# A change to a kernel

A Trainium2 kernel in raw Bass. Each change is traced through the code before it is run; then its result is given, and at the end why.

## The inputs

From the reference program:

~~~python
D_MODEL = 1024
BATCH = 1
SEQ = 1024
DEPTH = 2
DEC_BATCH = 8
DEC_SEQ = 8
PAST_LEN = 8192
PAGE_SIZE = 128
N_MIXERS = 2
N_ATT_LAYERS = (DEPTH + 1) // 2
N_DN_LAYERS = DEPTH // 2
EPS = 1e-6
N_HEADS = 8
HEAD_DIM = D_MODEL // N_HEADS
N_KV_HEADS = 2
GROUP = N_HEADS // N_KV_HEADS
ATT_WIDTH = N_HEADS * HEAD_DIM
IDX_HEADS = 8
IDX_DIM = 64
TOPK_MAX = 256
Q_BLOCK = 128
ATT_SIZES = (ATT_WIDTH, N_KV_HEADS * HEAD_DIM, N_KV_HEADS * HEAD_DIM, IDX_HEADS * IDX_DIM, IDX_DIM, IDX_HEADS, ATT_WIDTH)
ATT_IN = 2 * ATT_WIDTH + 2 * N_KV_HEADS * HEAD_DIM + IDX_HEADS * IDX_DIM + IDX_DIM + IDX_HEADS
DN_HEADS = 8
DN_DK = 128
DN_DV = 128
DN_WIDTH = DN_HEADS * DN_DV
CONV_W = 4
CONV_DIM = 2 * DN_HEADS * DN_DK + DN_WIDTH
CHUNK = 64
DN_IN = CONV_DIM + DN_WIDTH + 2 * DN_HEADS
kernel_name = 'dsa_gated_deltanet_hybrid_step'
_drawn_inputs = setup_inputs
def setup_inputs(seed: int = 0) -> dict:
    key = jax.random.key(seed)
    ks = jax.random.split(key, 24)
    n_pages = PAST_LEN // PAGE_SIZE
    n_pool = (5 * DEC_BATCH * n_pages) // 4
    def nrm(k, shape, scale=1.0):
        return scale * jax.random.normal(k, shape, jnp.float32)
    page_table = jax.random.permutation(ks[7], n_pool)[: DEC_BATCH * n_pages].reshape(DEC_BATCH, n_pages).astype(jnp.int32)
    dt = jnp.exp(jax.random.uniform(ks[20], (N_DN_LAYERS, DN_HEADS), jnp.float32, np.log(1e-3), np.log(1e-1)))
    return {
        'x_prompt': nrm(ks[0], (BATCH, SEQ, D_MODEL)),
        'x_sample': nrm(ks[1], (DEC_BATCH, DEC_SEQ, D_MODEL)),
        'cache_k': nrm(ks[2], (n_pool, PAGE_SIZE, N_ATT_LAYERS, N_KV_HEADS, HEAD_DIM)),
        'cache_v': nrm(ks[3], (n_pool, PAGE_SIZE, N_ATT_LAYERS, N_KV_HEADS, HEAD_DIM)),
        'cache_idx_k': nrm(ks[4], (n_pool, PAGE_SIZE, N_ATT_LAYERS, IDX_DIM)),
        'state_dn_S': nrm(ks[5], (DEC_BATCH, N_DN_LAYERS, DN_HEADS, DN_DK, DN_DV), 0.1),
        'state_dn_conv': nrm(ks[6], (DEC_BATCH, N_DN_LAYERS, CONV_W - 1, CONV_DIM)),
        'page_table': page_table,
        'att_norm': 1.0 + nrm(ks[8], (N_ATT_LAYERS, D_MODEL), 0.05),
        'att_w_in': nrm(ks[9], (N_ATT_LAYERS, D_MODEL, ATT_IN), D_MODEL ** -0.5),
        'att_q_gain': 1.0 + nrm(ks[10], (N_ATT_LAYERS, HEAD_DIM), 0.05),
        'att_k_gain': 1.0 + nrm(ks[11], (N_ATT_LAYERS, HEAD_DIM), 0.05),
        'att_ik_gain': 1.0 + nrm(ks[12], (N_ATT_LAYERS, IDX_DIM), 0.05),
        'att_w_out': nrm(ks[13], (N_ATT_LAYERS, ATT_WIDTH, D_MODEL), ATT_WIDTH ** -0.5),
        'dn_norm': 1.0 + nrm(ks[14], (N_DN_LAYERS, D_MODEL), 0.05),
        'dn_w_in': nrm(ks[15], (N_DN_LAYERS, D_MODEL, DN_IN), D_MODEL ** -0.5),
        'dn_conv_w': nrm(ks[16], (N_DN_LAYERS, CONV_W, CONV_DIM), CONV_W ** -0.5),
        'dn_A_log': jnp.log(jax.random.uniform(ks[17], (N_DN_LAYERS, DN_HEADS), jnp.float32, 1.0, 16.0)),
        'dn_dt_bias': dt + jnp.log(-jnp.expm1(-dt)),
        'dn_o_gain': 1.0 + nrm(ks[18], (N_DN_LAYERS, DN_DV), 0.05),
        'dn_w_out': nrm(ks[19], (N_DN_LAYERS, DN_WIDTH, D_MODEL), DN_WIDTH ** -0.5),
    }
def setup_inputs(seed=0):
    import zlib
    import numpy as np
    out = dict(_drawn_inputs(seed))
    spreads = {}
    factors = {'att_q_gain': 8.0}
    for name, (base, spread) in spreads.items():
        noise = np.random.default_rng([zlib.crc32(name.encode()), seed]).standard_normal(out[name].shape)
        drawn = base * np.exp(spread * noise) if base else spread * noise
        out[name] = __import__('jax').numpy.asarray(drawn.astype(out[name].dtype))
    for name, factor in factors.items():
        out[name] = (out[name] * factor).astype(out[name].dtype)
    return out
~~~

## The kernel

This version passes the check below. Parts that the changes do not touch are left out, as marked.

~~~python
from contextlib import ExitStack
import numpy as np
import concourse.bass as bass
from concourse import mybir
F32 = mybir.dt.float32
I32 = mybir.dt.int32
U32 = mybir.dt.uint32
ALU = mybir.AluOpType
ACT = mybir.ActivationFunctionType
AX = mybir.AxisListType
P = 128
DM = 1024
KT = DM // P
SEQ = 1024
NT = SEQ // P + 1
ROWS = NT * P
DB, DS = 8, 8
# ... lines 18 to 22 left out
H, G, HD = 8, 2, 128
# ... lines 24 to 27 left out
NB = SEQ // P
# ... lines 29 to 36 left out
GROUPS = ((2, 3), (4, 5, 6, 7))
SEARCH = [(group, k) for group in GROUPS for k in range(32 + len(group))]
# ... lines 39 to 45 stand in the diff
SEQ_ORDER = (0, 1, 4, 5, 2, 3, 6, 7)
NGI = PAST // (KEYS * P)
RING = 8
FRONT = {"tri": "c_tri", "blk": "c_blk", "m1c": "c_m1", "m2c": "c_m2", "lev": "c_lev", "bsel": "c_bsel", "i16": "c_i16", "b16": "c_b16"}
def cols(n):
    return slice(0, NS) if n == 0 else slice(NS + (n - 1) * P, NS + n * P)
def rows(n):
    return slice(0, NS if n == 0 else P)
# ... lines 54 to 63 left out
    def link(ins):
        n[0] += 1
        ins.then_inc(sem, 1)
        eng.wait_ge(sem, n[0])
# ... lines 68 to 73 left out
def prompt_topk(keep, junk, dve, link):
    def block(i):
        return keep["key_mask"][:, KM[i]:KM[i + 1]]
    cnt, rej, cand, room = (keep[k] for k in ("bs_cnt", "bs_rej", "bs_cand", "bs_room"))
# ... lines 78 to 89 left out
    def bit(group, k):
# ... lines 91 to 95 left out
        else:
# ... lines 97 to 99 left out
            nxt = 1 << (b - 1) if b else 0
# ... lines 101 to 122 left out
        self.keep, self.group, self.junk, self.sums, self.late, self.limit, self.nxt = keep, group, junk, sums, late, limit, nxt
# ... lines 124 to 165 left out
    d, keep = env["dram"], env["keep"]
# ... lines 167 to 170 left out
        def sb(name, shape, dt=F32):
            return ctx.enter_context(nc.sbuf_tensor(name, shape, dt))
        def sem(name):
            return new_sem(nc, env, "ix_" + name)
# ... lines 175 to 200 left out
        ident, xnT, ikT, iw_nat, key_mask = (keep[k] for k in ("ident", "xnT", "ikT", "iw_nat", "key_mask"))
# ... lines 202 to 206 left out
        xg_ok, ssx_ok, rsx_ok, tp_done, tp_evac = (sem(s) for s in ("xg_ok", "ssx_ok", "rsx_ok", "tp_done", "tp_evac"))
# ... lines 208 to 528 left out
    rows = d["cache_idx_k"].rearrange("n (j r) l e -> (n j) (r l e)", r=KEYS)
# ... lines 530 to 535 left out
    d, keep = env["dram"], env["keep"]
# ... lines 537 to 541 left out
        def sb(name, shape, dt=F32):
            return ctx.enter_context(nc.sbuf_tensor(name, shape, dt))
        def sem(name):
            return new_sem(nc, env, name)
# ... lines 546 to 673 left out
def head_project(nc, env, between):
    d, keep = env["dram"], env["keep"]
    m, NC, ACC = NT, 5, 6
    QK = (H + G) * HD
    with ExitStack() as ctx:
        def sb(name, shape, dt=F32):
            return ctx.enter_context(nc.sbuf_tensor(name, shape, dt))
        def sem(name):
            return new_sem(nc, env, "hp_" + name)
        wo = keep["wo"][:].rearrange("p h n -> p (h n)")
# ... lines 684 to 697 left out
        sums, late, limit, nxt = (sb(k, [P, 4]) for k in ("sign_sums", "too_high", "sign_limit", "next_float"))
        tpb = ctx.enter_context(nc.psum_tensor("tpb", [P, 2, 4, P], F32))
        acc = ctx.enter_context(nc.psum_tensor("acc", [P, ACC, 512], F32))
        ident, xnT, wa, kT, kTn, v_nat, rsx = (keep[k] for k in ("ident", "xnT", "w_kvq", "kT", "kT_new", "v_nat", "rsx"))
        wa_in, wb_in = env["wa_in"], [sem(f"wb_in{c}") for c in range(3)]
        const_in, gains_ok, pool_chain, qsc_ok = sem("const_in"), sem("gains_ok"), sem("pool_chain"), sem("qsc_ok")
        tp_done, tp_evac, mm_done, raw_ok, ssh_ok, rsh_ok, acc_rd, nat_ok = (
            sem(s) for s in ("tp_done", "tp_evac", "mm_done", "raw_ok", "ssh_ok", "rsh_ok", "acc_rd", "nat_ok"))
# ... lines 706 to 714 left out
        at = {q: k for k, q in enumerate(seq)}
# ... lines 716 to 797 left out
            def bank(n, c):
                k = at[n, c]
                if k >= ACC:
                    before = seq[k - ACC]
                    if before in raw_at:
                        pe.wait_ge(raw_ok, raw_at[before])
                    else:
                        pe.wait_ge(acc_rd, gate_at[before])
                return k
# ... lines 807 to 965 left out
        def _(dve):
            toplink = env["topk_chain"]["link"]
            topk, first = prompt_topk(keep, junk, dve, toplink), TOPK_IN["heads"][0]
# ... lines 969 to 1006 left out
def selection_homes(home):
    rows, at = {}, 4224
# ... lines 1009 to 1012 left out
        rows[name] = v if dt is F32 else v.bitcast(dt)
        at += width
    return rows
def extraction(env, sem):
    keep = env["keep"]
    scores, top_v, top_i = keep["scores"], keep["top_v"], keep["top_i"]
    state = {}
    def run(dve, first, last):
        link = state.setdefault("link", chain(dve, sem))
        for n in range(first, last):
# ... lines 1023 to 1026 left out
            elif n % 3 == 1:
# ... lines 1028 to 1031 left out
def prompt_attend(nc, env, between):
    d, keep = env["dram"], env["keep"]
# ... lines 1034 to 1040 stand in the diff
            return ctx.enter_context(nc.sbuf_tensor(name, shape, dt))
        def sem(name):
            return new_sem(nc, env, name)
        q, gate, x, og = (keep["first_blk"][k] for k in ("q", "gate", "x", "og"))
        lm = sb("lm", [P, LR, SEQ])
        nmx = sb("nmx_blk", [P, H])
# ... lines 1047 to 1053 stand in the diff
        nxt, ss, rss = keep["dn_ahead"], keep["dn_ss"], keep["dn_rs"]
        mhalf = sb("mhalf_pa", [P, 1])
        x1_in, ss_ok, rs_ok, xn_ok = [env["stores"]["dx_in0"], env["stores"]["dx_in1"]], *(env["stores"][k] for k in ("dss_ok", "drs_ok", "dxn_ok"))
        heads_out = [env["stores"][f"st{u}"] for u in range(2)]
        gx_in = sem("gx_in")
        half_ok = sem("half_pa")
        once = env["stores"]["pa_once"]
        q_in = [env["first_blk"][0], env["first_blk"][3]]
        g_in, xb_in = ([env["first_blk"][k], sem(t)] for k, t in ((1, "g_in1"), (2, "xb_in1")))
# ... lines 1063 to 1068 stand in the diff
        o_done = sem("ob_done")
        o_taken = sem("ob_taken")
        og_ok, og_last, ri_ok = sem("og_ok"), sem("og_last"), sem("ri_ok")
        pch = sem("pool_chain_pa")
        LAST_HALF = 2 * NB - 1
        y_out = [env["stores"][f"y1_out{u}"] for u in range(2)]
        dv = sem("dve_chain_pa")
        uses = [("l", 0), ("l", 1)]
        turns = []
        for s in range(NH + 1):
            i, h = divmod(s, H)
            if s + 2 < NH:
# ... lines 1081 to 1088 stand in the diff
        tp_at, n = {}, 0
        for t in turns:
            tp_at[t] = n
# ... lines 1092 to 1097 stand in the diff
        @block.sync
        def _(sp):
            def rows(i):
                return slice((i + 1) * P, (i + 2) * P)
            def load_q(i):
                sp.dma_start(q[:, i % 2, :, :].rearrange("p a b -> p (a b)"), d["qT_d"][rows(i), :]).then_inc(q_in[i % 2], 16)
            def load_gate(i):
                sp.dma_start(gate[:, i % 2, :], d["gate_d"][rows(i), :]).then_inc(g_in[i % 2], 16)
            def load_x(i):
                sp.dma_start(x[:, i % 2, :], d["x_all"][rows(i), :]).then_inc(xb_in[i % 2], 16)
            for rows_out, tile in env["last_heads"]:
                sp.dma_start(rows_out, tile).then_inc(heads_out[0], 16)
            sp.wait_ge(heads_out[0], 16 * (4 * (NT // 2) + 1))
            sp.wait_ge(heads_out[1], 16 * 4 * (NT // 2))
            load_gate(1)
            load_x(1)
            for i in range(NB):
                if i + 2 < NB:
                    sp.wait_ge(ring_done, at["l", i * H + H - 1] + 1)
# ... lines 1117 to 1142 stand in the diff
                v = og[:, i % 2, 512 * u:512 * (u + 1)]
                if u == 0:
                    pool.wait_ge(g_in[i % 2], 16 * (i // 2 + 1))
                pool.wait_ge(o_taken, 4 * k + 4)
# ... lines 1147 to 1150 left out
            def rms(t):
# ... lines 1152 to 1162 stand in the diff
                n = at[u]
                if n >= 2:
                    kind, k = uses[n - 2]
                    pe.wait_ge(lm_ok if kind == "l" else y_ok, k + 1)
                return ring[:, n % 2, :]
            def logits(hc):
# ... lines 1169 to 1171 left out
                dst = claim(("l", hc))
# ... lines 1173 to 1176 left out
            def turn(t, src, count):
                for n in range(0, count, 4):
                    b = tp_at[t] + n // 4
                    if b >= 2:
                        pe.wait_ge(tp_evac, b - 1)
# ... lines 1182 to 1187 left out
            def weigh(hc):
                g = hc % H // GRP
# ... lines 1190 to 1195 stand in the diff
                ins.then_inc(o_done, 1)
            def turn_out(i):
                pe.wait_ge(og_ok, min(2 * (i + 1), LAST_HALF))
# ... lines 1199 to 1213 stand in the diff
                i, h = divmod(hc, H)
                if hc + 2 < NH:
# ... lines 1216 to 1229 stand in the diff
                h, w = hc % H, tiles(hc) * P
# ... lines 1231 to 1233 left out
            def evac(t, count, dst):
                for n in range(0, count, 4):
                    b, m = tp_at[t] + n // 4, min(4, count - n)
                    act.wait_ge(tp_done, b + 1)
                    out, src = dst[:, n:n + m, :].rearrange("p a b -> p (a b)"), tpb[:, b % 2, 0:m, :].rearrange("p a b -> p (a b)")
# ... lines 1239 to 1247 stand in the diff
                if i >= 2 and h == 0:
                    act.wait_ge(tp_done, turned(("og", i - 2)))
                act.copy(og[:, i % 2, h * HD:(h + 1) * HD], ops[:, hc % 2, 0:HD]).then_inc(o_taken, 1)
            exps(0)
            for hc in range(NH):
                i, h = divmod(hc, H)
                if i >= 1 and h == OG_AT:
                    out_turned(i - 1)
                if hc + 1 < NH:
                    exps(hc + 1)
                if i == SQUARE_AT and h in (6, 7):
                    t = h - 6
                    act.wait_ge(x1_in[t], 16)
                    if t == 1:
                        act.wait_ge(ss_ok, 1)
# ... lines 1263 to 1271 stand in the diff
            link = chain(dve, dv)
            def masked(hc):
                i, h = divmod(hc, H)
                w = tiles(hc) * P
                dve.wait_ge(ring_done, at["l", hc] + 1)
                if hc >= LR:
                    dve.wait_ge(tp_done, turned(("p", hc - LR)))
                if hc >= H:
                    dve.wait_ge(exp_ok, hc - H + 1)
                dve.tensor_tensor_reduce(lm[:, hc % LR, 0:w], ring[:, at["l", hc] % 2, 0:w], key_mask[:, KM[i]:KM[i] + w],
# ... lines 1282 to 1288 left out
            def normed(hc):
                i, h = divmod(hc, H)
                if hc == 4 * LAST_HALF:
                    dve.wait_ge(og_ok, LAST_HALF - 1)
                    dve.wait_ge(g_in[i % 2], 16 * (i // 2 + 1))
                dve.wait_ge(exp_ok, hc + 1)
                link(dve.reciprocal(ri[:, h:h + 1], rs[:, h:h + 1]))
# ... lines 1296 to 1316 stand in the diff
                    normed(hc - 2)
                elif hc >= 2 and (hc - 2) % 4 == 3:
                    inverse((hc - 2) // 4)
                if i == NORM_AT and h in (6, 7):
                    t = h - 6
# ... lines 1322 to 1332 stand in the diff
        for n, (key, reader) in enumerate(uses):
            seen[id(reader)] = seen.get(id(reader), 0) + 1
            self.at[key], self.turn[key] = n, seen[id(reader)]
    def slot(self, key):
        return self.at[key] % self.size
    def claim(self, pe, key):
        n = self.at[key]
        if n >= self.size:
            before, reader = self.uses[n - self.size]
            pe.wait_ge(reader, self.turn[before])
        return n % self.size
    def filled(self, key):
        return self.at[key] + 1
KR, EARLY_KEYS = 8, 4
# ... lines 1347 to 1349 left out
def gather_keys_of(pool, env, j):
    keep = env["keep"]
    rows = keep["scores"][:, 0:512 * KR].rearrange("p (r c e) -> p r c e", c=2, e=256)
# ... lines 1353 to 1357 left out
def dn_inputs(nc, env, between):
    d, keep = env["dram"], env["keep"]
# ... lines 1360 to 1362 left out
    with ExitStack() as ctx:
        def sb(name, shape, dt=F32):
            return ctx.enter_context(nc.sbuf_tensor(name, shape, dt))
        def sem(name):
            return new_sem(nc, env, name)
        wz_rest = keep["home"][:, 0:KT * 528].rearrange("p (k n) -> p k n", k=KT)
        baT = sb("ba_turned", [P, 2 * P])
        ahead = keep["dn_ahead"]
# ... lines 1371 to 1379 left out
        acc = ctx.enter_context(nc.psum_tensor("acc_dn", [P, 6, 512], F32))
        ba, al, dtb, w_ch, cw_n = (keep[k] for k in ("ba", "a_log", "dt_bias", "w_ch", "conv_w_nat"))
        junk = w_ch[:, WR, :, :].rearrange("p k n -> p (k n)")
        once = sem("dn_once")
        wz_in = [env["stores"]["wz_in0"], sem("wz_in1"), sem("wz_in2")]
        x_in = [env["stores"]["dx_in0"], env["stores"]["dx_in1"], sem("dx_in2")]
        y_out = [env["stores"][f"y1_out{u}"] for u in range(2)]
        ss_ok, rs_ok, xn_ok = (env["stores"][k] for k in ("dss_ok", "drs_ok", "dxn_ok"))
        tp_done, tp_evac = sem("dtp_done"), sem("dtp_evac")
# ... lines 1389 to 1392 left out
        prod, sa_ok, sb_ok, t_ok, p1_ok, p5_ok, u1_ok, u2_ok, c22_ok, c12_ok, c21_ok = (
            sem("dz_" + k) for k in ("prod", "sa_ok", "sb_ok", "t_ok", "p1_ok", "p5_ok", "u1_ok", "u2_ok", "c22_ok", "c12_ok", "c21_ok"))
        st = [env["stores"][f"z_out{u}"] for u in range(2)]
        PAIRS, PRODUCTS = NB // 2, 7
        half1, half2 = slice(0, 4), slice(4, 8)
        w0, w1 = keep["w_z0"][:], wz_rest[:, :, 0:512]
        b11, b12, b21, b22 = w0[:, half1, :], w1[:, half1, :], w0[:, half2, :], w1[:, half2, :]
        T1, T2, T3, T4 = (keep["w_kvq"][:].rearrange("p k n -> p (k n)")[:, 2048 * k:2048 * (k + 1)].rearrange("p (k n) -> p k n", k=4) for k in range(4))
        room = keep["w_out_s"][:].rearrange("p h n -> p (h n)")
        S1, S2, S3, S4 = (room[:, 512 * k:512 * (k + 1)].rearrange("p (k n) -> p k n", k=4) for k in range(4))
        p1, p5, u1, u2 = (room[:, 2048 + 512 * k:2048 + 512 * (k + 1)] for k in range(4))
        def made(p, r):
            return PRODUCTS * (p - 1) + r + 1
        def gated(n):
            return 2 * n + 2 if n < 2 else 4 * (n // 2) + 3 + n % 2
        def bank(p, k):
            return acc[:, 3 * ((p - 1) % 2) + k, :]
# ... lines 1410 to 1416 left out
        def _(sp):
            def rows(n):
                return slice((n + 1) * P, (n + 2) * P)
            def load(n):
                sp.wait_ge(y_out[n % 2], 16 * (n // 2 + 1))
                sp.dma_start(x[n % XR], d["y1_d"][rows(n), :]).then_inc(x_in[n % XR], 16)
            def load_w(c):
# ... lines 1424 to 1430 stand in the diff
            sp.dma_start(go[:], d["dn_o_gain"][0:1, :].partition_broadcast(P)).then_inc(once, 16)
            sp.dma_start(al[:], d["dn_A_log"][0:1, :].partition_broadcast(P)).then_inc(once, 16)
            sp.dma_start(dtb[:], d["dn_dt_bias"][0:1, :].partition_broadcast(P)).then_inc(once, 16)
# ... lines 1434 to 1436 left out
            def store(n):
                sp.wait_ge(gz_ok, n + 1)
                sp.dma_start(d["z_d"][rows(n), :], gz[:, n % 2, :]).then_inc(st[n % 2], 16)
# ... lines 1440 to 1487 left out
        def _(pe):
# ... lines 1489 to 1502 left out
            def product(dst, left, right, first, last):
                for k in range(4):
                    ins = pe.matmul(dst, left[:, k, :], right[:, k, :], start=(first and k == 0), stop=(last and k == 3), skip_group_check=True)
                ins.then_inc(prod, 1)
# ... lines 1507 to 1565 left out
            def evac(n):
                for u in range(2):
                    act.wait_ge(tp_done, 2 * n + u + 1)
                    act.copy(xT[:, 4 * u:4 * u + 4, n * P:(n + 1) * P], tpb[:, u, :, :]).then_inc(tp_evac, 1)
# ... lines 1570 to 1621 left out
        def _(dve):
# ... lines 1623 to 1648 left out
            def sums_a(p):
# ... lines 1650 to 1654 left out
                link(dve.tensor_tensor(S1, tokens(n + 1, half1), tokens(n + 1, half2), ALU.add))
                dve.tensor_tensor(S2, S1, tokens(n, half1), ALU.subtract).then_inc(sa_ok, 1)
            def sums_b(p):
                n = 2 * p
                if p >= 2:
                    dve.wait_ge(prod, made(p - 1, 5))
                dve.wait_ge(sa_ok, p)
                dve.tensor_tensor(S3, tokens(n, half1), tokens(n + 1, half1), ALU.subtract)
                dve.tensor_tensor(S4, tokens(n, half2), S2, ALU.subtract).then_inc(sb_ok, 1)
# ... lines 1664 to 1670 stand in the diff
                dve.tensor_tensor(T4, T2, b21, ALU.subtract).then_inc(t_ok, 1)
                dve.wait_ge(t_ok, 1)
            def part1(p):
                dve.wait_ge(p1_ok, p)
                if p >= 2:
                    dve.wait_ge(c12_ok, p - 1)
                dve.tensor_tensor(u1, p1, bank(p, 1), ALU.add).then_inc(u1_ok, 1)
            def part2(p):
# ... lines 1679 to 1687 left out
            def out12(p):
                dve.wait_ge(prod, made(p, 5))
                dve.wait_ge(u1_ok, p)
                dve.tensor_tensor(th[:, 0, 512:1024], u1, bank(p, 2), ALU.add).then_inc(c12_ok, 1)
            def out21(p):
                dve.wait_ge(prod, made(p, 6))
                dve.tensor_tensor(th[:, 1, 0:512], u2, bank(p, 0), ALU.subtract).then_inc(c21_ok, 1)
# ... lines 1695 to 1745 left out
        ins = dve.tensor_scalar(found[:, g, :], sel["pg2"], float(n), sel["ptf"][:, n:n + 1], ALU.is_equal, ALU.mult)
# ... lines 1747 to 1753 left out
def conv_attend(nc, env, between):
    d, keep = env["dram"], env["keep"]
    ident, xT, kTn, cw, og = (keep[k] for k in ("ident", "xT", "kT_new", "conv_w", "og_s"))
# ... lines 1757 to 1759 left out
    NCH = CONV // P
# ... lines 1761 to 1769 left out
    PAIRS = NCH // 2
    PRODUCTS = 7
# ... lines 1772 to 1784 left out
    def made(i, r):
        return PRODUCTS * (i - 1) + r + 1
    with ExitStack() as ctx:
        def sb(name, shape, dt=F32):
            return ctx.enter_context(nc.sbuf_tensor(name, shape, dt))
        def sem(name):
            return new_sem(nc, env, name)
# ... lines 1792 to 1795 left out
        sums = sb("weight_sums", [P, 4, 4, P])
# ... lines 1797 to 1823 left out
        wo = [keep["w_out_s"][:], keep["scores"][:, 0:H * 512].rearrange("p (h n) -> p h n", h=H)]
# ... lines 1825 to 1835 left out
        acc2 = ctx.enter_context(nc.psum_tensor("acc_ch2", [P, 512], F32))
        bank = (acc[:, 0, :], acc[:, 1, :], acc2[:])
# ... lines 1838 to 1843 left out
        half1, half2 = slice(0, 4), slice(4, 8)
        b11, b21, b22 = xT[:, half1, 0:512], xT[:, half2, 0:512], xT[:, half2, 512:1024]
        t1x, t2x, t3x = keep["w_out_s"][:, half1, :], keep["w_out_s"][:, half2, :], xT[:, half1, 512:1024]
        S1, S2, S3, S4 = (sums[:, k, :, :] for k in range(4))
        w_in, cw_in = env["w_ch_in"] + [sem("w_ch3_in")], env["cw_in"]
        prod, p1_ok, p5_ok, c11_ok, s12_ok, s34_ok, t_ok, u1_ok, u2_ok, c22_ok, c12_ok, c21_ok = (
            sem("st_" + s) for s in ("prod", "p1_ok", "p5_ok", "c11_ok", "s12_ok", "s34_ok", "t_ok", "u1_ok", "u2_ok", "c22_ok", "c12_ok", "c21_ok"))
# ... lines 1851 to 2028 left out
            def product(i, r, dst, left, right, first, last):
                for k in range(4):
                    ins = pe.matmul(dst, left[:, k, :], right[:, k, :], start=(first and k == 0), stop=(last and k == 3), skip_group_check=True)
                ins.then_inc(prod, 1)
                beside(pair_point(i, r))
# ... lines 2034 to 2109 left out
            def out11(i):
                act.wait_ge(prod, made(i, 3))
                act.wait_ge(conv_ok, 2 * i - 1)
                act.copy(xp[:, 0, 3:3 + 512], bank[0]).then_inc(c11_ok, 1)
# ... lines 2114 to 2220 left out
            def part1(i):
                dve.wait_ge(p1_ok, i)
                if i >= 2:
                    dve.wait_ge(c12_ok, i - 1)
                dve.tensor_tensor(u1[:], p1[:], bank[1], ALU.add).then_inc(u1_ok, 1)
            def part2(i):
                dve.wait_ge(prod, made(i, 4))
                if i >= 2:
                    dve.wait_ge(c21_ok, i - 1)
                dve.tensor_tensor(u2[:], p1[:], bank[1], ALU.add).then_inc(u2_ok, 1)
            def out22(i):
                dve.wait_ge(p5_ok, i)
                dve.wait_ge(u2_ok, i)
                dve.wait_ge(tail_ok, 2 * i)
                dve.wait_ge(conv_ok, 2 * i)
                dve.tensor_tensor(xp[:, 1, 3 + 512:], u2[:], p5[:], ALU.add).then_inc(c22_ok, 1)
            def out12(i):
                dve.wait_ge(prod, made(i, 5))
                dve.wait_ge(u1_ok, i)
                dve.wait_ge(tail_ok, 2 * i - 1)
                dve.wait_ge(conv_ok, 2 * i - 1)
                dve.tensor_tensor(xp[:, 0, 3 + 512:], u1[:], bank[2], ALU.add).then_inc(c12_ok, 1)
            def out21(i):
                dve.wait_ge(prod, made(i, 6))
                dve.tensor_tensor(xp[:, 1, 3:3 + 512], u2[:], bank[0], ALU.subtract).then_inc(c21_ok, 1)
# ... lines 2246 to 2297 left out
            def gated(t):
                dve.wait_ge(ot_done, t + 1)
                for g in range(G):
                    hh = slice(g * GRP, (g + 1) * GRP)
                    ins = dve.tensor_tensor(og[:, hh, t * QT:(t + 1) * QT], lgt[:, g * HD:(g + 1) * HD].rearrange("p (q h) -> p h q", h=H)[:, hh, :],
                                            gT[g][:, :, t * QT:(t + 1) * QT], ALU.mult)
                ins.then_inc(o_ok, 1)
# ... lines 2305 to 2371 left out
def dn_sample(nc, env):
    d, keep = env["dram"], env["keep"]
    ident, cw = keep["ident"], keep["conv_w"]
    NCH = CONV // P
# ... lines 2376 to 2380 left out
    with ExitStack() as ctx:
        def sb(name, shape, dt=F32):
            return ctx.enter_context(nc.sbuf_tensor(name, shape, dt))
        def sem(name):
            return new_sem(nc, env, "sm_" + name)
# ... lines 2386 to 2414 left out
        acc = ctx.enter_context(nc.psum_tensor("acc_s", [P, 2, 512], F32))
        cbp = ctx.enter_context(nc.psum_tensor("cb_ps", [P, 2, 512], F32))
        beta, g = keep["beta"], keep["g"]
        once = sem("once")
# ... lines 2419 to 2603 left out
            def gated(n):
                cs = slice(n * CG, (n + 1) * CG)
                dve.wait_ge(tanh_ok, n + 1)
                dve.scalar_tensor_tensor(y[:, cs, :], thc[:, cs, :], 1.0, y[:, cs, :], ALU.add, ALU.mult).then_inc(silu_ok, 1)
# ... lines 2608 to 2639 left out
def dn_scan(nc, env):
    d, keep = env["dram"], env["keep"]
# ... lines 2642 to 2644 left out
    with ExitStack() as ctx:
        def sb(name, shape, dt=F32):
            return ctx.enter_context(nc.sbuf_tensor(name, shape, dt))
        def sem(name):
            return new_sem(nc, env, "sc_" + name)
        wo = keep["home"][:].rearrange("p (h n) -> p h n", h=H)
# ... lines 2651 to 2665 left out
        LN = H * NB
# ... lines 2667 to 2669 left out
        prod = sb("blk_prod", [LN, 512])
# ... lines 2671 to 2691 left out
        ogT = sb("ogT_dn", [P, H, P])
# ... lines 2693 to 2701 left out
        PA = ctx.enter_context(nc.psum_tensor("PA", [P, 4, 512], F32))
        PB = ctx.enter_context(nc.psum_tensor("PB", [P, 3, 512], F32))
        PY = ctx.enter_context(nc.psum_tensor("PY", [P, 512], F32))
# ... lines 2705 to 2725 left out
        PAIRS = DB // 2
# ... lines 2727 to 3122 left out
            def turned(n):
                for r in range(2):
                    rb.claim(pe, ("oT", n, r))
                    pe.wait_ge(og_ok if r else half_ok, n + 1)
                    for h in range(HG):
                        ins = pe.transpose(b4(("oT", n, r))[:, h, :], o[:, HG * r + h, :], ident[:])
                    ins.then_inc(fb, 1)
# ... lines 3130 to 3345 left out
            def turned(n):
                for r in range(2):
                    if n == NT - 1:
                        act.wait_ge(fa, ra.filled(("oT", n, r)))
                        act.copy(ogT[:, hs(r), :], a4(("oT", n, r))).then_inc(a_act, 1)
                        continue
                    act.wait_ge(fb, rb.filled(("oT", n, r)))
                    act.copy(ogT[:, hs(r), :], b4(("oT", n, r))).then_inc(b_act, 1)
# ... lines 3354 to 3568 left out
            def sums(n):
                for r in range(2):
                    dve.wait_ge(fb, rb.filled(("oi", n, r)))
                    if n == 0:
                        dve.wait_ge(qs_ok, r + 1)
                    else:
                        dve.wait_ge(b_act, rb.turn["qS", n, r])
                    dve.tensor_tensor(o[:, hs(r), :], b4(("oi", n, r)), qs[:, hs(r), :], ALU.add).then_inc(b_dve, 1)
# ... lines 3577 to 3683 left out
    q, hh = p // 8, p % 8
# ... lines 3685 to 3700 left out
def build(nc, d):
    with ExitStack() as ctx:
        def sb(name, shape, dt=F32, c=ctx):
            return c.enter_context(nc.sbuf_tensor(name, shape, dt))
        keep = {"ident": sb("ident", [P, P]), "beta": sb("beta", [P, NT, H]), "g": sb("g", [P, NT, H])}
        stores = {k: ctx.enter_context(nc.semaphore(k)) for k in (
            "st0", "st1", "ik_out0", "ik_out1", "ik_out2", "iwl_out", "pa_once", "wz_in0", "dx_in0", "dx_in1", "dss_ok", "drs_ok", "dxn_ok", "wo_s_in0", "wo_s_in1", "xs_in", "dg_in", "ws_in0", "ws_in1", "ws_in2", "ys_done", "front_in", "q1_in", "gy1_in", "ss_in", "nbs_out", "extract", "y1_out0", "y1_out1", "z_out0", "z_out1",
            "qkv_out0", "qkv_out1", "qkv_out2", "qkv_out3", "qkv_out4", "qkv_out5", "nb_out", "y2_out0", "y2_out1", "s_out")}
        env = {"dram": d, "keep": keep, "stores": stores, "sems": []}
# ... lines 3710 to 3712 left out
            keep[name] = late.enter_context(nc.sbuf_tensor(name, shape, dt, side="right"))
# ... lines 3714 to 3738 left out
            keep["wo"] = sb("w_out_att", [P, H, DM], F32, att)
# ... lines 3740 to 3742 left out
                keep[name] = ahead_rows.enter_context(nc.sbuf_tensor(name, shape, F32, side="right"))
# ... lines 3744 to 3753 left out
        ring = keep["S_s"][:].rearrange("p a b -> p (a b)")
# ... lines 3755 to 3784 left out
    ins = {k: v for k, v in a.items() if k not in ("x_sample", "x_prompt")}
# ... lines 3786 to 3810 left out
~~~

## The check

Each version is built for the chip and then run in the instruction-level simulator with its race detector on. The run must end, and the outputs must be finite and agree with the reference within bounds. A version can fail by a data race, a semaphore race, a deadlock, NaN or inf, wrong values, a read of memory that it has not written, or a refusal by the build. The simulator fills memory that was never written with NaN and refuses most reads of bytes that still belong to an earlier tile.

## Change 1, to the kernel above

~~~diff
--- before.py
+++ after.py
@@ -39,7 +39,7 @@
 TOPK_IN = {"index": (0, 3), "index_late": (3, 6), "sample_scores": (6, 40), "heads": (34 + 32, len(SEARCH))}
 SIGN_FROM = 40 - 34
 NX = 3 * TOPK // 8
-NX_P, NX_B = 55, 93
+NX_P, NX_L, NX_B = 55, 91, 93
 NX_C = 0
 WR = 3
 KEYS, RPG = 16, 8
@@ -1034,7 +1034,10 @@
     ident, kT, v_nat, key_mask, wo = (keep[k] for k in ("ident", "kT", "v_nat", "key_mask", "wo"))
     NH = NB * H
     LR = 3
-    OG_AT, Y_AT, RES_AT = 3, 4, 5
+    OG_AT, Y_AT = 3, 6
+    PAIRS = NB // 2
+    ORDER = ("11", "S2", "S1", "12", "S3", "S4", "22")
+    LAST_ORDER = ("11", "12", "S2", "S1", "S3", "S4", "22")
     SQUARE_AT, NORM_AT = 3, 6
     with ExitStack() as ctx:
         def sb(name, shape, dt=F32):
@@ -1047,7 +1050,14 @@
         rs = sb("rs_blk", [P, H])
         ri = sb("ri_blk", [P, H])
         pT = sb("pT_blk", [P, 2, NB, P])
-        ogT = sb("ogT_blk", [P, H, P])
+        room = keep["xnT"][:].rearrange("p k n -> p (k n)")
+        ogT = [sb("ogT_blk", [P, H, P])[:], room[:, 7680:8704].rearrange("p (h q) -> p h q", h=H)]
+        T1, T2, T4 = (room[:, 2048 * k:2048 * (k + 1)].rearrange("p (h n) -> p h n", h=4) for k in range(3))
+        S1, S2 = (room[:, 6144 + 512 * k:6144 + 512 * (k + 1)].rearrange("p (h q) -> p h q", h=4) for k in range(2))
+        uv = room[:, 7168:7680]
+        half1, half2 = slice(0, 4), slice(4, 8)
+        b11, b12, b21, b22 = (wo[:, hh, 512 * c:512 * (c + 1)] for hh in (half1, half2) for c in range(2))
+        a11, a12, a21, a22 = (ogT[t][:, hh, :] for t in range(2) for hh in (half1, half2))
         ring = ctx.enter_context(nc.psum_tensor("ring", [P, 2, SEQ], F32))
         tpb = ctx.enter_context(nc.psum_tensor("tp_blk", [P, 2, 4, P], F32))
         ops = ctx.enter_context(nc.psum_tensor("o_blk", [P, 2, 512], F32))
@@ -1063,6 +1073,8 @@
         ring_done = sem("ring_done")
         lm_ok = sem("lm_ok")
         y_ok = sem("y_ok")
+        prod, t_ok, s_ok, s4_ok, s_last, s4_last, p1_ok, u1_ok, u2_ok, c11_ok, c12_ok, c22_ok, px12, pxu2 = (
+            sem("yp_" + t) for t in ("prod", "t_ok", "s_ok", "s4_ok", "s_last", "s4_last", "p1_ok", "u1_ok", "u2_ok", "c11_ok", "c12_ok", "c22_ok", "px12", "pxu2"))
         exp_ok = sem("p_ok")
         tp_done = sem("tpb_done")
         tp_evac = sem("tpb_evac")
@@ -1081,8 +1093,8 @@
                 uses.append(("l", s + 2))
             if (h == OG_AT and 1 <= i) or s == NH:
                 turns.append(("og", i - 1 if s < NH else NB - 1))
-            if (h == Y_AT and 1 <= i) or s == NH:
-                uses.append(("y", i - 1 if s < NH else NB - 1))
+            if (h == Y_AT and i in (2, 4, 6)) or s == NH:
+                uses.append(("y", i // 2 - 1))
             if s < NH:
                 turns.append(("p", s))
         at = {u: n for n, u in enumerate(uses)}
@@ -1092,6 +1104,14 @@
             n += 2 if t[0] == "og" else (t[1] // H + 4) // 4
         def tiles(hc):
             return hc // H + 1
+        def made(p, name):
+            return 7 * p + (ORDER if p < PAIRS - 1 else LAST_ORDER).index(name) + 1
+        def bank(p, k):
+            return ring[:, at["y", p] % 2, 512 * k:512 * (k + 1)] if k < 2 else ops[:, 0, :]
+        def blocks_before(hc):
+            return sum(H * i + Y_AT <= hc for i in (2, 4, 6))
+        def part(t, c):
+            return x[:, t % 2, 512 * c:512 * (c + 1)]
         def turned(t):
             return tp_at[t] + (2 if t[0] == "og" else (tiles(t[1]) + 3) // 4)
         block = ctx.enter_context(nc.Block())
@@ -1117,26 +1137,47 @@
                     load_q(i + 2)
                     sp.wait_ge(og_ok, 2 * (i + 1))
                     load_gate(i + 2)
-                if i == NB - 1:
-                    env["last_rows"] = x[:, i % 2, :]
-                    continue
-                sp.wait_ge(y_ok, i + 1)
-                sp.dma_start(d["y1_d"][(i + 1) * P:(i + 2) * P, :], x[:, i % 2, :]).then_inc(y_out[i % 2], 16)
-                if i + 2 < NB:
-                    sp.wait_ge(y_out[i % 2], 16 * (i // 2 + 1))
-                    load_x(i + 2)
-                if i == 0:
-                    sp.wait_ge(heads_out[0], 16 * (4 * (NT // 2 + 1) + 1))
-                if i < 2:
-                    sp.dma_start(nxt[:, i, :], d["y1_d"][rows(i), :]).then_inc(x1_in[i], 16)
+                if i % 2 == 1 and i < NB - 1:
+                    sp.wait_ge(y_ok, i // 2 + 1)
+                    for t in (i - 1, i):
+                        sp.dma_start(d["y1_d"][rows(t), :], x[:, t % 2, :]).then_inc(y_out[t % 2], 16)
+                    if i == 1:
+                        sp.wait_ge(heads_out[0], 16 * (4 * (NT // 2 + 1) + 1))
+                    for t in (i - 1, i):
+                        sp.wait_ge(y_out[t % 2], 16 * (t // 2 + 1))
+                        load_x(t + 2)
+                        if t < 2:
+                            sp.dma_start(nxt[:, t, :], d["y1_d"][rows(t), :]).then_inc(x1_in[t], 16)
                 if i == NORM_AT - 2:
                     sp.wait_ge(ss_ok, 2)
                     sp.dma_start(nxt[:, 2, :], d["dn_norm"][0:1, :].partition_broadcast(P)).then_inc(gx_in, 16)
                     sp.dma_start(keep["w_z0"][:], d["dn_w_in"].rearrange("l (k p) n -> p (l k) n", p=P)[:, :, CONV:CONV + 512]).then_inc(env["stores"]["wz_in0"], 16)
+            env["last_rows"] = x
         @block.gpsimd
         def _(pool):
             link = chain(pool, pch)
             link(pool.memset(mhalf[:], -0.5))
+            def sums(p):
+                pool.wait_ge(tp_evac, turned(("og", 2 * p + 1)))
+                if p >= 1:
+                    pool.wait_ge(prod, 7 * p)
+                link(pool.tensor_tensor(S1, a21, a22, ALU.add))
+                pool.tensor_tensor(S2, S1, a11, ALU.subtract)
+                pool.tensor_tensor(a21, a11, a21, ALU.subtract).then_inc(s_ok, 1)
+            def rows_out(p):
+                a, b = 2 * p, 2 * p + 1
+                for t in (a, b):
+                    pool.wait_ge(xb_in[t % 2], 16 * (p + 1))
+                pool.wait_ge(u1_ok, p + 1)
+                pool.tensor_tensor(part(a, 1), part(a, 1), uv, ALU.add).then_inc(px12, 1)
+                if p < PAIRS - 1:
+                    pool.wait_ge(s_ok, p + 1)
+                    pool.wait_ge(prod, made(p, "S2"))
+                    pool.tensor_tensor(S2, a12, S2, ALU.subtract).then_inc(s4_ok, 1)
+                pool.wait_ge(u2_ok, p + 1)
+                pool.wait_ge(c22_ok, p + 1)
+                pool.tensor_tensor(part(b, 1), part(b, 1), uv, ALU.add)
+                pool.tensor_tensor(part(b, 0), part(b, 0), uv, ALU.add).then_inc(pxu2, 1)
             def gated(k):
                 i, u = divmod(k, 2)
                 hh = slice(4 * u, 4 * u + 4)
@@ -1152,11 +1193,27 @@
                 pool.wait_ge(ss_ok, t + 1)
                 link(pool.tensor_scalar(ss[:, t, :], ss[:, t, :], 1.0 / DM, EPS, ALU.mult, ALU.add))
                 pool.tensor_tensor(rss[:, t, :], ss[:, t, :], mhalf[:], ALU.pow).then_inc(rs_ok, 1)
-            for k in range(LAST_HALF):
+            pool.wait_ge(once, 32)
+            link(pool.tensor_tensor(T1, b12, b11, ALU.subtract))
+            gated(0)
+            gated(1)
+            pool.tensor_tensor(T2, b22, T1, ALU.subtract).then_inc(t_ok, 1)
+            gated(2)
+            gated(3)
+            sums(0)
+            pool.tensor_tensor(b12, b22, b12, ALU.subtract).then_inc(t_ok, 1)
+            pool.wait_ge(t_ok, 2)
+            pool.tensor_tensor(T4, T2, b21, ALU.subtract).then_inc(t_ok, 1)
+            for k in range(4, LAST_HALF):
                 gated(k)
+                if k % 4 == 0:
+                    rows_out(k // 4 - 1)
+                if k % 4 == 3:
+                    sums(k // 4)
                 if k == 2 * SQUARE_AT + 2:
                     rms(0)
                     rms(1)
+            rows_out(PAIRS - 1)
         @block.tensor
         def _(pe):
             def claim(u):
@@ -1190,6 +1247,8 @@
                 pe.wait_ge(tp_evac, turned(("p", hc)))
                 if hc >= 2:
                     pe.wait_ge(o_taken, hc - 1)
+                if hc % 2 == 0 and blocks_before(hc):
+                    pe.wait_ge(c12_ok, blocks_before(hc))
                 for k in range(tiles(hc)):
                     ins = pe.matmul(ops[:, hc % 2, 0:HD], pT[:, hc % 2, k, :], v_nat[:, k + 1, g * HD:(g + 1) * HD],
                                     start=(k == 0), stop=(k == tiles(hc) - 1))
@@ -1199,15 +1258,37 @@
                 if i == NB - 1:
                     pe.wait_ge(og_last, 4)
                 turn(("og", i), og[:, i % 2, :], H)
-            def out_proj(i):
-                dst = claim(("y", i))
-                pe.wait_ge(tp_evac, turned(("og", i)))
-                if i == 0:
-                    pe.wait_ge(once, 32)
-                for a in range(0, DM, 512):
-                    for h in range(H):
-                        ins = pe.matmul(dst[:, a:a + 512], ogT[:, h, :], wo[:, h, a:a + 512], start=(h == 0), stop=(h == H - 1))
-                ins.then_inc(ring_done, 1)
+            def product(p, name):
+                last = p == PAIRS - 1
+                if name == "11":
+                    claim(("y", p))
+                    pe.wait_ge(tp_evac, turned(("og", 2 * p if last else 2 * p + 1)))
+                    dst, left, right, first, end = bank(p, 0), a11, b11, True, False
+                elif name == "S2":
+                    pe.wait_ge(s_last if last else s_ok, 1 if last else p + 1)
+                    pe.wait_ge(t_ok, 1)
+                    dst, left, right, first, end = bank(p, 1), S2, T2, True, True
+                elif name == "S1":
+                    pe.wait_ge(o_taken, NH if last else H * (2 * p + 2) + Y_AT - 1)
+                    dst, left, right, first, end = bank(p, 2), S1, T1, True, False
+                elif name == "12":
+                    pe.wait_ge(p1_ok, p + 1)
+                    dst, left, right, first, end = bank(p, 0), a12, b21, False, True
+                elif name == "S3":
+                    pe.wait_ge(u1_ok, p + 1)
+                    pe.wait_ge(t_ok, 2)
+                    dst, left, right, first, end = bank(p, 1), a21, b12, True, True
+                elif name == "S4":
+                    pe.wait_ge(c22_ok, p + 1)
+                    pe.wait_ge(s4_last if last else s4_ok, 1 if last else p + 1)
+                    dst, left, right, first, end = bank(p, 2), S2, b22, False, True
+                else:
+                    pe.wait_ge(c11_ok, p + 1)
+                    pe.wait_ge(t_ok, 3)
+                    dst, left, right, first, end = bank(p, 0), a22, T4, True, True
+                for k in range(4):
+                    ins = pe.matmul(dst, left[:, k, :], right[:, k, :], start=(first and k == 0), stop=(end and k == 3), skip_group_check=True)
+                ins.then_inc(prod, 1)
             logits(0)
             logits(1)
             for hc in range(NH):
@@ -1216,14 +1297,17 @@
                     logits(hc + 2)
                 if i >= 1 and h == OG_AT:
                     turn_out(i - 1)
-                if i >= 1 and h == Y_AT:
-                    out_proj(i - 1)
+                if i in (2, 4, 6) and h == Y_AT:
+                    for name in ORDER:
+                        product(i // 2 - 1, name)
                 turn_probs(hc)
                 if hc >= 1:
                     weigh(hc - 1)
             weigh(NH - 1)
+            product(PAIRS - 1, "11")
             turn_out(NB - 1)
-            out_proj(NB - 1)
+            for name in LAST_ORDER[1:]:
+                product(PAIRS - 1, name)
         @block.scalar
         def _(act):
             def exps(hc):
@@ -1239,9 +1323,14 @@
                     ins = act.copy(out, src)
                     ins.then_inc(tp_evac, 1)
             def out_turned(i):
-                if i >= 1:
-                    act.wait_ge(ring_done, at["y", i - 1] + 1)
-                evac(("og", i), H, ogT)
+                if i >= 2:
+                    act.wait_ge(prod, 7 * (i // 2))
+                evac(("og", i), H, ogT[i % 2])
+            def first_product(p):
+                act.wait_ge(prod, made(p, "11"))
+                if p >= 1:
+                    act.wait_ge(pxu2, p)
+                act.copy(uv, bank(p, 0)).then_inc(p1_ok, 1)
             def take_out(hc):
                 i, h = divmod(hc, H)
                 act.wait_ge(o_done, hc + 1)
@@ -1263,9 +1352,12 @@
                     act.activation(nxt[:, 2, :], nxt[:, t, :], ACT.Square, accum_out=ss[:, t, :]).then_inc(ss_ok, 1)
                 if hc >= 2:
                     take_out(hc - 2)
+                if i in (2, 4, 6) and h == Y_AT:
+                    first_product(i // 2 - 1)
                 evac(("p", hc), tiles(hc), pT[:, hc % 2, :, :])
             take_out(NH - 2)
             take_out(NH - 1)
+            first_product(PAIRS - 1)
             out_turned(NB - 1)
         @block.vector
         def _(dve):
@@ -1296,21 +1388,52 @@
                 dve.wait_ge(o_taken, hc + 1)
                 dve.scalar_tensor_tensor(og[:, i % 2, h * HD:(h + 1) * HD], og[:, i % 2, h * HD:(h + 1) * HD], ri[:, h:h + 1],
                                          gate[:, i % 2, h * HD:(h + 1) * HD], ALU.mult, ALU.mult).then_inc(og_last, 1)
-            def residual(i):
-                xv = x[:, i % 2, :]
-                dve.wait_ge(xb_in[i % 2], 16 * (i // 2 + 1))
-                dve.wait_ge(ring_done, at["y", i] + 1)
-                dve.tensor_tensor(xv, xv, ring[:, at["y", i] % 2, :], ALU.add).then_inc(y_ok, 1)
+            def last_sums():
+                dve.wait_ge(tp_evac, turned(("og", NB - 1)))
+                dve.wait_ge(prod, 7 * (PAIRS - 1))
+                link(dve.tensor_tensor(S1, a21, a22, ALU.add))
+                dve.tensor_tensor(S2, S1, a11, ALU.subtract)
+                dve.tensor_tensor(a21, a11, a21, ALU.subtract).then_inc(s_last, 1)
+            def last_sum4():
+                dve.wait_ge(s_last, 1)
+                dve.wait_ge(prod, made(PAIRS - 1, "S2"))
+                dve.tensor_tensor(S2, a12, S2, ALU.subtract).then_inc(s4_last, 1)
+            def part1(p):
+                dve.wait_ge(p1_ok, p + 1)
+                dve.wait_ge(prod, made(p, "S2"))
+                dve.tensor_tensor(uv, uv, bank(p, 1), ALU.add).then_inc(u1_ok, 1)
+            def out22(p):
+                dve.wait_ge(xb_in[1], 16 * (p + 1))
+                dve.wait_ge(prod, made(p, "S1"))
+                v = part(2 * p + 1, 1)
+                dve.tensor_tensor(v, v, bank(p, 2), ALU.add).then_inc(c22_ok, 1)
+            def out11(p):
+                dve.wait_ge(xb_in[0], 16 * (p + 1))
+                dve.wait_ge(prod, made(p, "12"))
+                v = part(2 * p, 0)
+                dve.tensor_tensor(v, v, bank(p, 0), ALU.add).then_inc(c11_ok, 1)
+            def part2(p):
+                dve.wait_ge(prod, made(p, "S3"))
+                dve.wait_ge(px12, p + 1)
+                dve.tensor_tensor(uv, uv, bank(p, 1), ALU.add).then_inc(u2_ok, 1)
+            def out12(p):
+                dve.wait_ge(prod, made(p, "S4"))
+                dve.wait_ge(px12, p + 1)
+                v = part(2 * p, 1)
+                dve.tensor_tensor(v, v, bank(p, 2), ALU.add).then_inc(c12_ok, 1)
+            def out21(p):
+                dve.wait_ge(prod, made(p, "22"))
+                dve.wait_ge(pxu2, p + 1)
+                v = part(2 * p + 1, 0)
+                dve.tensor_tensor(v, v, bank(p, 0), ALU.subtract).then_inc(y_ok, 1)
             def span(hc):
                 i, h = divmod(hc, H)
-                return (0.5 * i + 0.28 if i >= 3 and hc < NH - 3 else 0.0) + (13.9 if i >= 1 and h == Y_AT else 0.0)
+                return (0.5 * i + 0.28 if i >= 3 and hc < NH - 3 else 0.0) + (18.0 if i in (2, 4, 6) and h == Y_AT else 0.0)
             total, ahead = sum(span(hc) for hc in range(NH)), 0.0
             masked(0)
             masked(1)
             for hc in range(NH):
                 i, h = divmod(hc, H)
-                if i >= 1 and h == RES_AT:
-                    residual(i - 1)
                 if hc + 2 < NH:
                     masked(hc + 2)
                 if hc - 2 >= 4 * LAST_HALF:
@@ -1322,11 +1445,35 @@
                     dve.wait_ge(rs_ok, t + 1)
                     dve.wait_ge(gx_in, 16)
                     dve.scalar_tensor_tensor(nxt[:, t, :], nxt[:, t, :], rss[:, t, :], nxt[:, 2, :], ALU.mult, ALU.mult).then_inc(xn_ok, 1)
-                between(dve, NX_P + int((NX_B - NX_P) * ahead / total + 0.5), NX_P + int((NX_B - NX_P) * (ahead + span(hc)) / total + 0.5))
+                first, end = (NX_P + int((NX_L - NX_P) * v / total + 0.5) for v in (ahead, ahead + span(hc)))
                 ahead += span(hc)
+                if i in (2, 4, 6) and h == Y_AT:
+                    p = i // 2 - 1
+                    a, b, c = (min(first + k, end) for k in (1, 2, 3))
+                    between(dve, first, a)
+                    part1(p)
+                    between(dve, a, b)
+                    out22(p)
+                    out11(p)
+                    between(dve, b, c)
+                    part2(p)
+                    out12(p)
+                    out21(p)
+                    first = c
+                between(dve, first, end)
+            p = PAIRS - 1
             normed(NH - 2)
             normed(NH - 1)
-            residual(NB - 1)
+            last_sums()
+            out11(p)
+            between(dve, NX_L, NX_L + 1)
+            part1(p)
+            last_sum4()
+            out22(p)
+            between(dve, NX_L + 1, NX_L + 2)
+            part2(p)
+            out12(p)
+            out21(p)
 class Ring:
     def __init__(self, size, uses):
         self.size, self.uses, self.at, self.turn, seen = size, uses, {}, {}, {}
@@ -1424,7 +1571,8 @@
                 a, w = CH[c]
                 sp.dma_start(wz_rest[:, :, a - CONV - 512:a - CONV - 512 + w],
                              d["dn_w_in"].rearrange("l (k p) n -> p (l k) n", p=P)[:, :, a:a + w]).then_inc(wz_in[c], 16)
-            sp.dma_start(d["y1_d"][NB * P:(NB + 1) * P, :], env["last_rows"]).then_inc(y_out[(NB - 1) % 2], 16)
+            for n in (NB - 2, NB - 1):
+                sp.dma_start(d["y1_d"][rows(n), :], env["last_rows"][:, n % 2, :]).then_inc(y_out[n % 2], 16)
             load(2)
             load_w(1)
             load_w(2)
@@ -1664,7 +1812,8 @@
             def inputs():
                 dve.wait_ge(wz_in[0], 16)
                 dve.wait_ge(wz_in[1], 16)
-                dve.wait_ge(y_out[(NB - 1) % 2], 16 * (NB // 2))
+                for t in range(2):
+                    dve.wait_ge(y_out[t], 16 * (NB // 2))
                 link(dve.tensor_tensor(T1, b12, b11, ALU.subtract))
                 link(dve.tensor_tensor(T2, b22, T1, ALU.subtract))
                 dve.tensor_tensor(T3, b22, b12, ALU.subtract)
~~~

### Trace

1. Hunks in diff order.
- Constants: `NX_L = 91` added.
- Setup: `Y_AT` becomes 6 and `RES_AT` goes. `PAIRS`, `ORDER` and `LAST_ORDER` appear.
- Buffers: `ogT` becomes two tiles, the second in `keep["xnT"]` at 7680:8704. T1, T2, T4, S1, S2 and `uv` take xnT 0:7680. a and b block views are added.
- Semaphores: 14 new `yp_*` names.
- `uses`: one ("y", p) per pair, at i in (2, 4, 6) with h == 6 and at s == NH, in place of one per tile.
- Helpers `made`, `bank` (two ring banks plus `ops[:, 0, :]`), `blocks_before`, `part`.
- SP: y1 stores in pairs; `last_rows` is the whole x.
- Pool: T sums, S sums, `rows_out`.
- PE: `weigh` gains a `c12_ok` wait; `out_proj` is replaced by `product`.
- ACT: new gate in `out_turned`, plus `first_product`.
- DVE: `residual` is replaced by seven helpers; the `between` schedule changes.
- dn_inputs: stores tiles 6 and 7, waits both `y_out`.

2. Algebra. Is the seven-product scheme right? The views give a11, a12 from tile 2p and a21, a22 from tile 2p+1; b11, b12 come from half1 and b21, b22 from half2.
- Bank 0 holds P1, is copied to `uv`, then a12·b21 accumulates with `first` False: C11.
- `uv` += S2·T2 is U2. Pool adds it to part(a,1). Bank 2 holds S1·T1 + S4·b22: C12.
- `uv` += S3·T3 is U3. part(b,1) gets P5 + U3: C22. part(b,0) gets U3 − a22·T4: C21.
The identities are correct. Each product uses one full 2 KiB bank, and groups open at the same time lie in different banks, so no group clears an open group's bits.

3. Do Pool's sums have complete inputs? `link` on T1 precedes T2. `b12` is overwritten with T3 after T1 read it. `pool.wait_ge(t_ok, 2)` precedes T4. In `sums`, S1 is linked before S2 and before the in-place `a21`. The `s_ok` increment sits on the last of the three; each Q7 core takes Pool instructions in order and an instruction completes when all cores are done, so it covers S2. Closed.

4. Is `uv` safe? ACT writes it after `pxu2` of the previous pair. DVE's part1 waits `p1_ok`. Pool reads after `u1_ok` and DVE's part2 waits `px12`. Pool reads again after `u2_ok`, and the next `first_product` waits `pxu2`. Closed by those waits.

5. Is bank 2 shared safely with even-head `weigh`? Block 0 runs at hc = 22. Product S1 waits `o_taken` 8·2+6−1 = 21, so head 20 is out of bank 0. ACT at hc = 22 does `take_out(20)` before `first_product(0)`, so that wait is met. `weigh(22)` waits `c12_ok` 1, since blocks_before(22) = 1. Closed.

6. Is ogT overwritten early? `out_turned(2)` runs at i = 3, h = 3 and waits `prod` 7; block 0 ended at hc = 22. `out_turned(4)` waits 14, given at hc = 38. Pool's reads of a12 are behind `s4_ok`, which product S4 waits. Closed.

7. Does Pool's order stall anything for block 0? `sums(0)` follows gated(3) and waits for og tile 1, evacuated at hc = 19; PE needs `og_ok` 4 for that, given by gated(3). `rows_out(0)` follows gated(4), which needs `o_taken` 20, reached at hc = 21. Block 0 can complete and gives `y_ok` 1. SP at i = 1 waits `y_ok` 1 after loading q(3) and gate(3), so nothing earlier hangs on it.

8. Ring counting. The removed `out_proj` ended with `ins.then_inc(ring_done, 1)`. The new `product` ends with `ins.then_inc(prod, 1)` and never touches `ring_done`. The y uses still stand in `uses`, and `at` enumerates them. The reader is unchanged: `dve.wait_ge(ring_done, at["l", hc] + 1)`. Is one increment per logit call all that is left? The ending of `logits` is left out, but the old numbering (one increment per y use, wait of index + 1) fits only one increment per logits use. `claim` shows only waits, and no added line increments `ring_done`.

9. Run after block 0. `uses` reads l0..l24 at indices 0..24, y0 at 25, l25 at 26, l26 at 27, l27 at 28.
- masked(24): waits 25, and logits 24 gives 25. Good.
- masked(25): waits 27. Logits 25 gives only 26; logits 26 gives 27.
- Does logits 26 need masked(25)? Index 27 claims the slot of index 25, which is y0, so it waits `y_ok` 1, already met. masked(25) goes ahead one use late.
- masked(26): waits 28, from logits 27, whose claim waits `lm_ok` 26 (l25). Met.
So with one y use behind, the two-slot ring still moves.

10. Run after block 1, which is issued at hc = 38 after logits(40). l40 is index 41, y1 is index 42, l41 is 43, l42 is 44, l43 is 45.
- masked(40): waits 42. Logits 40 leaves 41. Logits 41 at PE hc = 39 gives 42; index 43 claims l40's slot, because 43 − 2 = 41.

11. That last claim needs `lm_ok` 41, which is masked(40) itself. Is step 9's slack already gone at this point? In `uses` the entry before y1 is l40 at index 41, and n − 2 for l41 (43) is 41, so the claim of logits 41 does wait for `lm_ok` 41. After y0 the analogous case was masked(24), whose offset was 0. Here masked(40) has offset 1 and its awaited increment is logits 41's, gated on masked(40).

12. Order against the DVE block: at DVE hc = 38, `masked(hc + 2)` = masked(40) comes before `part1(1)`. `ring_done` is 41 there and DVE wants 42. PE goes through logits(40), then block 1: product 11 (claim waits `lm_ok` 40, met), S2 and S1, while 12 waits `p1_ok`, which ACT gives. S3 waits `u1_ok` 2, which needs part1(1) behind the stalled masked(40) on the same DVE queue. PE stops at S3, so logits 41 is never issued. The cycle is masked(40) → logits 41 → S3 → part1(1) → masked(40).

13. Could anything else raise `ring_done`? ACT, Pool and SP hunks only wait on other semaphores; SP only waits on this one. The cycle stays closed whatever the timing.

14. Remaining places. dn_inputs: `y_out` reaches 64 on each slot (tiles 0,2,4,6 and 1,3,5,7), matching `16 * (NB // 2)`. Whether xnT is free of other readers in this phase rests on lines left out; its size from `cols` is 8·1088 = 8704 floats, matching the last slice.

15. Weighing: products, `uv`, bank 2 and ogT close. The lost `ring_done` increment of the y uses does not. It costs only lateness after block 0 and is a certain stop at hc = 38. Forecast: a deadlock.

Verdict before the run: it deadlocks (chance of passing: 4 in 100).

### Result

The version deadlocked.

~~~text
DeadlockException: Deadlock detected!
simulate(): machine quiescent with 19 timeline(s) still parked — deadlock:
  core 0 I-4232: parked on SemWait { wait: SyncWait { sync_type: semaphore, id: 226, ant_name: Some("y_ok"), wait_mode: sem_ge_imm, wait_value: Some(2), wait_reg: None }, receive_overhead_ns: 0 }
  core 0 I-4342: parked on SemWait { wait: SyncWait { sync_type: semaphore, id: 234, ant_name: Some("yp_u1_ok"), wait_mode: sem_ge_imm, wait_value: Some(2), wait_reg: None }, receive_overhead_ns: 35 }
  core 0 I-4995: parked on SemWait { wait: SyncWait { sync_type: semaphore, id: 234, ant_name: Some("yp_u1_ok"), wait_mode: sem_ge_imm, wait_value: Some(2), wait_reg: None }, receive_overhead_ns: 12 }
  core 0 I-5990: parked on SemWait { wait: SyncWait { sync_type: semaphore, id: 242, ant_name: Some("tpb_done"), wait_mode: sem_ge_imm, wait_value: Some(53), wait_reg: None }, receive_overhead_ns: 8 }
[cut]
~~~

## Trying a fix

Steps 8 to 12 found this fault: `yp_u1_ok` 2 and `y_ok` 2 are its stalled S3 and second block; the message is cut before `ring_done`. Both printed `ring_done` waits, on DVE and SP, must count logits uses only, since `prod` now counts the products.

~~~diff
--- before.py
+++ after.py
@@ -1134,5 +1134,5 @@
             for i in range(NB):
                 if i + 2 < NB:
-                    sp.wait_ge(ring_done, at["l", i * H + H - 1] + 1)
+                    sp.wait_ge(ring_done, i * H + H)
                     load_q(i + 2)
                     sp.wait_ge(og_ok, 2 * (i + 1))
@@ -1366,5 +1366,5 @@
                 i, h = divmod(hc, H)
                 w = tiles(hc) * P
-                dve.wait_ge(ring_done, at["l", hc] + 1)
+                dve.wait_ge(ring_done, hc + 1)
                 if hc >= LR:
                     dve.wait_ge(tp_done, turned(("p", hc - LR)))
~~~

With one increment per logits call, `masked(40)` waits for 41, which PE gives before block 1, so `part1(1)` can run. SP's last such wait becomes 48, given by logits 47. Slot reuse still goes by `lm_ok` and `y_ok`. The risk lies in what the stop hid: blocks 1 to 3, the DVE sums of the last pair, and tiles 6 and 7 stored in `dn_inputs`, where left-out lines may reuse their memory. The printed waits close, so a pass is more likely. Chance of passing: 82 in 100.

The patched version passed the check.

The run confirms that counting logits calls ends the stall and that the blocks behind it pass in the simulator; it was not run on a chip. The patch cures the fault, adds no order and gives up nothing. The SP hunk was not tested alone. "must count logits uses only" is too strong: raising `ring_done` once per y block would also make index + 1 true. That a logits call raises it once rests on left-out lines.

## Why change 1 failed

A wait for at least a count must name a number that is reached only once the work it stands for is done, and that can be reached without anything that is itself held behind the wait. A number above the increments issued up to that point only delays the wait, as after block 0, until the missing increment never comes or depends on the waiter, as at `masked(40)`. `masked` and SP both take that number from a place in `uses`, where y entries also stand. Before the change `out_proj` raised `ring_done` once for each of them, which kept index + 1 true. The waits form a cycle of engine queues, so a chip would hang too (not run).

The trace in hindsight. The cause named is the real one. Step 8 found the lost increment; steps 10 to 12 carried it to the stall. Step 1 is false in one count: "`residual` is replaced by seven helpers"; eight are printed, `last_sums` to `out21`. Step 8 inferred that `logits` raises `ring_done` once per call, an ending left out; the passing run with `hc + 1` supports it. Step 14's doubt about other readers of xnT is settled for the simulator only, by the patched version.

To carry over. When a use keeps its place in a ring's numbering but its completion moves to another semaphore, recount every wait built from that index against the increments left, past the second such use as well as the first.
